# A change to a kernel

A Trainium2 kernel in raw Bass. Each change is traced through the code before it is run; then its result is given, and at the end why.

## The inputs

From the reference program:

~~~python
D_MODEL = 1024
BATCH = 1
SEQ = 256
DEPTH = 2
DEC_BATCH = 8
DEC_SEQ = 8
PAST_LEN = 2048
PAGE_SIZE = 128
MIX_WIDTH = D_MODEL
A_WIDTH = MIX_WIDTH // 2
B_WIDTH = MIX_WIDTH - A_WIDTH
CHUNK_A = 128
A_HEADS = 4
A_HEAD_DIM = A_WIDTH // A_HEADS
B_EXPAND = 128
B_HEADS = B_WIDTH // B_EXPAND
B_DK = B_EXPAND
B_DV = B_WIDTH // B_HEADS
B_QK = B_HEADS * B_DK
CHUNK_B = 64
IN_COLS = 2 * A_WIDTH + 2 * B_QK + 2 * B_WIDTH
SPLITS = [A_WIDTH, 2 * A_WIDTH, 2 * A_WIDTH + B_QK, 2 * A_WIDTH + 2 * B_QK, 2 * A_WIDTH + 2 * B_QK + B_WIDTH]
D_FF = 2816
N_EXPERTS = 8
TOP_K = 2
N_DENSE = (DEPTH + 1) // 2
N_MOE = DEPTH // 2
ALPHA = (2.0 * DEPTH) ** 0.25
BETA = (8.0 * DEPTH) ** -0.25
LN_EPS = 1e-5
RMS_EPS = 1e-6
kernel_name = "hymba_gmlp_hgrn2_deepnorm_adaln_moe_step"
_drawn_inputs = setup_inputs
def setup_inputs(seed: int = 0) -> dict:
    key = jax.random.key(seed)
    ks = jax.random.split(key, 32)
    def nrm(k, shape, scale):
        return jax.random.normal(k, shape, jnp.float32) * scale
    d = D_MODEL
    gate_offset = jnp.concatenate([jnp.zeros((2 * d,), jnp.float32), jnp.ones((d,), jnp.float32),
                                   jnp.zeros((2 * d,), jnp.float32), jnp.ones((d,), jnp.float32)])
    return {
        'x_prompt': nrm(ks[0], (BATCH, SEQ, d), 1.0),
        'x_sample': nrm(ks[1], (DEC_BATCH, DEC_SEQ, d), 1.0),
        'state_hgrn': nrm(ks[2], (DEPTH, DEC_BATCH, B_HEADS, B_DK, B_DV), 0.5),
        'c_prompt': nrm(ks[3], (BATCH, d), 1.0),
        'c_sample': nrm(ks[4], (DEC_BATCH, d), 1.0),
        'w_ada': nrm(ks[5], (DEPTH, d, 6 * d), 0.2 * d ** -0.5),
        'b_ada': nrm(ks[6], (DEPTH, 6 * d), 0.02) + gate_offset,
        'w_in': nrm(ks[7], (DEPTH, d, IN_COLS), d ** -0.5),
        'w_out': nrm(ks[8], (DEPTH, MIX_WIDTH, d), BETA * MIX_WIDTH ** -0.5),
        'a_ln_w': 1.0 + nrm(ks[9], (DEPTH, A_WIDTH), 0.02),
        'a_ln_b': nrm(ks[10], (DEPTH, A_WIDTH), 0.02),
        'a_ws': nrm(ks[11], (DEPTH, A_HEADS, CHUNK_A, CHUNK_A), CHUNK_A ** -0.5),
        'a_bs': 1.0 + nrm(ks[12], (DEPTH, A_HEADS, CHUNK_A), 0.02),
        'lb_logits': nrm(ks[13], (DEPTH, B_QK), 0.5),
        'b_norm_w': 1.0 + nrm(ks[14], (DEPTH, B_DV), 0.02),
        'ln1_w': 1.0 + nrm(ks[15], (DEPTH, d), 0.02),
        'ln1_b': nrm(ks[16], (DEPTH, d), 0.02),
        'ln2_w': 1.0 + nrm(ks[17], (DEPTH, d), 0.02),
        'ln2_b': nrm(ks[18], (DEPTH, d), 0.02),
        'w_ff_gate': nrm(ks[19], (N_DENSE, d, D_FF), d ** -0.5),
        'w_ff_up': nrm(ks[20], (N_DENSE, d, D_FF), d ** -0.5),
        'w_ff_down': nrm(ks[21], (N_DENSE, D_FF, d), BETA * D_FF ** -0.5),
        'w_router': nrm(ks[22], (N_MOE, d, N_EXPERTS), d ** -0.5),
        'e_gate': nrm(ks[23], (N_MOE, N_EXPERTS, d, D_FF), d ** -0.5),
        'e_up': nrm(ks[24], (N_MOE, N_EXPERTS, d, D_FF), d ** -0.5),
        'e_down': nrm(ks[25], (N_MOE, N_EXPERTS, D_FF, d), BETA * D_FF ** -0.5),
    }
def setup_inputs(seed=0):
    import zlib
    import numpy as np
    out = dict(_drawn_inputs(seed))
    spreads = {}
    factors = {'a_ln_w': 8.018, 'a_ln_b': 8.204, 'a_bs': 4.836, 'b_norm_w': 6.038}
    for name, (base, spread) in spreads.items():
        noise = np.random.default_rng([zlib.crc32(name.encode()), seed]).standard_normal(out[name].shape)
        drawn = base * np.exp(spread * noise) if base else spread * noise
        out[name] = __import__('jax').numpy.asarray(drawn.astype(out[name].dtype))
    for name, factor in factors.items():
        out[name] = (out[name] * factor).astype(out[name].dtype)
    return out
~~~

## The kernel

This version passes the check below. Parts that the changes do not touch are left out, as marked.

~~~python
from contextlib import ExitStack
import concourse.bass as bass
from concourse import mybir
ALU = mybir.AluOpType
ACT = mybir.ActivationFunctionType
AX = mybir.AxisListType
F32 = mybir.dt.float32
F32R = mybir.dt.float32r
I32 = mybir.dt.int32
P = 128
class Signal:
    def __init__(self, sem, per=1, base=0):
        self.sem, self.per, self.base = sem, per, base
    def at(self, turn, i=0):
        return turn * self.per + (self.base + i + 1)
def hybrid_trunk(nc, x_prompt, x_sample, state_hgrn, c_prompt, c_sample, w_ada, b_ada, w_in, w_out,
# ... lines 17 to 20 left out
    TP = x_prompt.shape[1]
    NB, DS = x_sample.shape[0], x_sample.shape[1]
    TS = NB * DS
    T = TP + TS
    DEPTH = w_ada.shape[0]
    KD = D // P
    H = a_ws.shape[1]
    AW = H * P
# ... lines 29 to 35 left out
    NT = len(TILES)
# ... lines 37 to 40 left out
    CW = 256
# ... lines 42 to 46 left out
    WIN_ORDER = [6, 7, 4, 5, 8, 9, 2, 3, 0, 1, 10, 11]
    ADA_A = 2 * KD * P // CW
    NADA = 6 * D // CW
    NWIN = len(WIN_ORDER)
# ... lines 51 to 58 left out
    parts = [w // CW for _, w in EB]
# ... lines 60 to 74 left out
    split_keys = [("win", 0, c) for c in WIN_ORDER] + [("wout", 0, c) for c in range(NWO)]
    split_keys += [(k, 0, c) for k, c in FFN_ORDER]
    split_keys += [("win", 1, c) for c in WIN_ORDER] + [("wout", 1, c) for c in range(NWO)]
    split_index = {key: i for i, key in enumerate(split_keys)}
    NSPLIT = len(split_keys)
    NALL = DEPTH * NADA
# ... lines 81 to 87 stand in the diff
    LATE = 4
    NEARLY = NALL - 3 * LATE
    group_ada, n = {}, ADA_A
    for key, cnt_ in GROUPS.items():
        group_ada[key] = list(range(n, n + cnt_))
        n += cnt_
# ... lines 94 to 100 stand in the diff
    for i in range(NWIN, NSPLIT):
        order += [("ada", late[i] + j) for j in range(LATE)] if i in late else []
        order += [("w", i)]
    order += [("ada", i) for i in range(NEARLY + 2 * LATE, NALL)]
    assert LATE == RAW
    assert sorted(i for k, i in order if k == "ada") == list(range(NALL))
    assert sorted(i for k, i in order if k == "w") == list(range(NSPLIT))
    loads, landed, times, holds, ring = [], {}, [0] * (RAW + 2), [None] * (RAW + 2), 0
    for key in order:
        if key[1] < (NWIN if key[0] == "w" else NEARLY):
# ... lines 111 to 119 left out
    assert NR % SPL == 0 and NR % RAW == 0 and all(w % CW == 0 for _, w in EB)
    with ExitStack() as ctx:
        def sb(name, shape, dt=F32, c=ctx):
            return c.enter_context(nc.sbuf_tensor(name, shape, dt))
        def signal(name, per=1, base=0):
            return Signal(ctx.enter_context(nc.semaphore(name)), per, base)
# ... lines 126 to 132 left out
        rep8 = sb("rep8", [DS, TS])
        same_seq = sb("same_seq", [TS, TS])
        in_seq = sb("in_seq", [TS, NB])
        in_half = sb("in_half", [TS, NB // 2])
# ... lines 137 to 140 left out
        vecT = sb("vecT", [P, DEPTH, NV])
        lbv = sb("lbv", [P, DEPTH, 2, H])
        lnA = sb("lnA", [P, DEPTH, 4 * KD])
        fold = sb("fold", [P, KD, NC])
        warm = sb("warm", [P, 1])
# ... lines 146 to 151 stand in the diff
        mixer = ExitStack()
        act_hi = sb("act_hi", [P, KD, T], F32R, c=mixer)
        act_lo = sb("act_lo", [P, KD, T], F32R, c=mixer)
        lvl_mask = sb("lvl_mask", [P, NL - 1, P], c=mixer)
        keep = sb("keep", [P, T], c=mixer)
        with ExitStack() as c1:
            vtok = sb("vtok", [P, NT, AW], c=c1)
            itok = sb("itok", [P, NT, AW], c=c1)
# ... lines 160 to 165 left out
            S = sb("S", [P, H, T], c=c1)
            kdsp = sb("kdsp", [P, SLOT], c=c1)
# ... lines 168 to 173 stand in the diff
            ws = sb("ws", [P, H, P], c=c1)
            wsT = sb("wsT", [P, H, P], c=c1)
            wsS = sb("wsS", [TS, H, TS], c=c1)
# ... lines 177 to 186 left out
        with ExitStack() as c2:
# ... lines 188 to 190 left out
            with ExitStack() as cx:
                sb("lnx_pad", [P, (NT * NE * P - 4 * T)], c=cx)
                lnx = sb("lnx", [P, 4, T], c=cx)
            with ExitStack() as cx:
                ln_rows = sb("ln_rows", [P, 2, D], c=cx)
# ... lines 196 to 206 left out
            before = sb("before", [P, P], c=c2)
# ... lines 208 to 224 left out
        with ExitStack() as c5:
# ... lines 226 to 230 left out
        banks = ctx.enter_context(nc.psum_tensor("bank", [P, 8, 512], F32))
        bank = [banks[:, i, :] for i in range(8)]
# ... lines 233 to 236 left out
        consts = signal("consts")
# ... lines 238 to 244 left out
        lo_ready = signal("lo_ready")
        ada_used = signal("ada_used")
# ... lines 247 to 260 stand in the diff
        ws_masked = signal("ws_masked")
        NEV = 4 * H + 4 * NT
        proj = signal("proj", NEV)
        proj_read = signal("proj_read", NEV)
# ... lines 265 to 269 left out
        E_ready = signal("E_ready", NL)
        Z_ready = signal("Z_ready", NL - 1)
# ... lines 272 to 278 stand in the diff
        kd_ready = signal("kd_ready", NT)
        sp_mm = signal("sp_mm", 2)
# ... lines 281 to 410 left out
        def _(sp):
            def load(key, s, old):
# ... lines 413 to 416 left out
                what = ("ada",) + divmod(key[1], NADA) if key[0] == "ada" else split_keys[key[1]]
                sp.dma_start(slot_as(raw_slot(s), what[0]), chunk_source(*what)).then_inc(raw_in[s].sem, 16)
# ... lines 419 to 423 left out
            sp.dma_start(xtok[0:TS, 2, :], x_sample.rearrange("b s d -> (b s) d")).then_inc(x_in.sem, 16)
            for l in range(DEPTH):
                for src, r0 in ((b_ada, V_ADA), (ln1_w, V_LN1W), (ln1_b, V_LN1B), (ln2_w, V_LN2W),
                                (ln2_b, V_LN2B), (lb_logits, V_LB), (b_norm_w, V_BN)):
                    n = src.shape[1] // P
                    sp.dma_start(vrow[r0:r0 + n, l, :], src[l].rearrange("(r p) -> r p", p=P)).then_inc(rows_in.sem, 16)
# ... lines 430 to 459 left out
        def _(pool):
# ... lines 461 to 466 left out
            link(pool.affine_select(out=ident[:], in_=ident[:], compare_op=ALU.not_equal, fill=1.0, base=0,
                                    pattern=[[-1, P]], channel_multiplier=1))
            pool.memset(cT[:], 0.0).then_inc(consts.sem, 1)
            pool.wait_ge(consts.sem, 1)
            link(pool.memset(ones[:], 1.0))
            link(pool.memset(lvl_mask[:], 0.0))
            for i, h in enumerate(LEVELS):
# ... lines 474 to 476 left out
                link(pool.affine_select(out=right, in_=one, compare_op=ALU.is_ge, fill=0.0, base=0,
                                        pattern=[[-2 * h, nb], [0, h]], channel_multiplier=1))
                link(pool.affine_select(out=right, in_=right, compare_op=ALU.is_ge, fill=0.0, base=h - 1,
                                        pattern=[[2 * h, nb], [0, h]], channel_multiplier=-1))
# ... lines 481 to 487 left out
            link(pool.affine_select(out=in_seq[:], in_=ones[0:TS, 0:NB], compare_op=ALU.is_ge, fill=0.0, base=0,
                                    pattern=[[-DS, NB]], channel_multiplier=1))
            link(pool.affine_select(out=in_seq[:], in_=in_seq[:], compare_op=ALU.is_ge, fill=0.0, base=DS - 1,
                                    pattern=[[DS, NB]], channel_multiplier=-1))
            link(pool.tensor_tensor(in_half[:], in_seq[:, 0:NB // 2], in_seq[:, NB // 2:NB], ALU.add))
            link(pool.affine_select(out=same_seq[:].rearrange("p (b s) -> p b s", s=DS),
                                    in_=in_seq[:].unsqueeze(2).to_broadcast([TS, NB, DS]), compare_op=ALU.is_ge,
                                    fill=0.0, base=0, pattern=[[DS, NB], [1, DS]], channel_multiplier=-1))
            link(pool.affine_select(out=lower_e[:], in_=ones[:, 0:NE * NE].rearrange("p (i j) -> p i j", j=NE),
                                    compare_op=ALU.is_ge, fill=0.0, base=-1, pattern=[[1, NE], [-1, NE]],
                                    channel_multiplier=0))
            link(pool.memset(eps[:, 0:1], LN_EPS))
            link(pool.memset(eps[:, 2:3], 32.0 * 32.0 * LN_EPS))
            pool.memset(eps[:, 1:2], RMS_EPS).then_inc(consts.sem, 1)
            for l in range(DEPTH):
# ... lines 503 to 512 left out
                    state_in(1)
                pool.memset(S[:], 0.0).then_inc(consts.sem, 1)
# ... lines 515 to 520 stand in the diff
                    pool.wait_ge(ada_used.sem, NEARLY)
                    state_in(0)
                    state_in(1)
                pool.wait_ge(vn_ready.sem, vn_ready.at(l))
                pool.dma_start(chunkv_prompt[l, 0], vtok[:, 1, :]).then_inc(cv_out.sem, 16)
                pool.dma_start(chunkv_sample[l].rearrange("b s a -> (b s) a"), vtok[0:TS, 2, :]).then_inc(cv_out.sem, 16)
# ... lines 527 to 535 left out
            pool.wait_ge(sp_out.sem, 16 * DEPTH)
            pool.wait_ge(cv_out.sem, 32 * DEPTH)
# ... lines 538 to 544 stand in the diff
                last = pool.tensor_scalar(xT[:, kk, :], xT[:, kk, :], lnA[:, DEPTH - 1, kk:kk + 1],
                                          lnA[:, DEPTH - 1, KD + kk:KD + kk + 1], ALU.mult, ALU.add)
# ... lines 547 to 551 left out
            pool.dma_start(ln_rows[:, 0, :], ln2_w[DEPTH - 1].partition_broadcast(P)).then_inc(fin_in.sem, 16)
            pool.dma_start(ln_rows[:, 1, :], ln2_b[DEPTH - 1].partition_broadcast(P)).then_inc(fin_in.sem, 16)
# ... lines 554 to 564 left out
        def chunk_end(key):
            kind, l, c = key
            if kind == "win":
                w = WIN_ORDER.index(c)
                tiles = sum(NT if WIN_ORDER[v] // 2 in (1, 4) else 2 for v in range(w + 1))
# ... lines 570 to 572 left out
            if kind == "gate":
                return g_mm.sem, g_mm.at(c, 1)
# ... lines 575 to 583 stand in the diff
        def scatter_bank(e, m):
            return (5, 7, 3, 4, 6)[m % 5] if e == NE - 1 else 0
# ... lines 586 to 590 left out
        NROWS = 7 * DEPTH + 1
# ... lines 592 to 595 left out
        def _(pe):
            def split_mm(out, xh, xl, wh, wl, start, stop, w_moves=False):
                if w_moves:
                    pe.matmul(out, xh, wh, start=start, stop=False)
                    pe.matmul(out, xh, wl, start=False, stop=False)
                    return pe.matmul(out, xl, wh, start=False, stop=stop)
                pe.matmul(out, wh, xh, start=start, stop=False)
                pe.matmul(out, wh, xl, start=False, stop=False)
                return pe.matmul(out, wl, xh, start=False, stop=stop)
            adas = [0]
            def ada(i, turn=True):
# ... lines 607 to 609 left out
                if half == 0 and before_it:
                    pe.wait_ge(ada_sum.sem, before_it[-1] + 1)
# ... lines 612 to 637 left out
            def win_first(l):
                parts_ = [(split_chunk(("win", l, WIN_ORDER[w])), w, m) for w in range(2) for m in range(2)]
                for kk in range(KD):
                    if kk % 2 == 0:
                        pe.wait_ge(h_lo.sem, h_lo.at(l, kk // 2))
# ... lines 643 to 651 left out
            def win_early():
# ... lines 653 to 659 left out
                chunk0 = split_chunk(("win", 0, WIN_ORDER[0]))
                for kk in range(KD // 2):
                    if kk % 2 == 0:
                        pe.wait_ge(h_lo.sem, h_lo.at(0, kk // 2))
# ... lines 664 to 666 left out
                chunk1 = split_chunk(("win", 0, WIN_ORDER[1]))
# ... lines 668 to 673 left out
                for kk in range(KD // 2, KD):
                    if kk % 2 == 0:
                        pe.wait_ge(h_lo.sem, h_lo.at(0, kk // 2))
# ... lines 677 to 679 left out
            def win(l, w):
                wh, wl = split_chunk(("win", l, WIN_ORDER[w]))
# ... lines 682 to 690 stand in the diff
                        else:
                            cols = slice(m * P, (m + 1) * P)
                            last = split_mm(b[:, 0:T], act_hi[:, kk, :], act_lo[:, kk, :],
                                            wh[:, kk, cols], wl[:, kk, cols], kk == 0, kk == KD - 1)
# ... lines 695 to 697 left out
                    if (l, w, m) == (0, NWIN - 1, 0):
                        ada_turn()
# ... lines 700 to 705 stand in the diff
                small = i == NL - 1 or LEVELS[i] < DS
                for t, t0, n in VTILES[:3 if small else 2]:
# ... lines 708 to 754 left out
            pe.wait_ge(consts.sem, 1)
# ... lines 756 to 771 left out
            for l in range(DEPTH):
                for w in range(NWIN):
# ... lines 774 to 777 left out
                    if w == 2:
                        pe.wait_ge(prep_in.sem, 16 * (4 * l + 2))
                        if l:
                            pe.wait_ge(ada_sum.sem, (NALL - LATE) // 2)
# ... lines 782 to 795 left out
                for t, t0, n in VTILES:
                    if t == 2:
                        pe.wait_ge(proj_read.sem, proj_read.at(l, NEV - 1))
# ... lines 799 to 818 left out
                pe.wait_ge(proj_read.sem, proj_read.at(l, NEV - 1))
# ... lines 820 to 860 left out
                def half_out(j, a):
                    wh, wl = split_chunk(("wout", l, j // 2))
# ... lines 863 to 898 left out
                if l == 0:
                    first = [(split_chunk((kind, 0, 0)), b0 + m, done) for kind, b0, done in (("gate", 1, g_mm), ("up", 3, u_mm))
                             for m in range(2)]
                    for kk in range(KD):
                        if kk % 2 == 0:
                            pe.wait_ge(h_lo.sem, h_lo.at(0, 4 + kk // 2))
# ... lines 905 to 912 left out
                    for kind, c in FFN_ORDER[2:]:
                        wh, wl = split_chunk((kind, 0, c))
# ... lines 915 to 956 left out
            for a in range(4):
                pe.wait_ge(hp_ready.sem, hp_ready.at(DEPTH - 1, 4 + a))
                pe.wait_ge(hs_ready.sem, hs_ready.at(DEPTH - 1, 4 + a))
# ... lines 960 to 972 left out
                                     start=True, stop=True)
# ... lines 974 to 980 stand in the diff
                    for r0, r1, _ in rows_of[t]:
# ... lines 982 to 992 left out
            def fill(rd, p, f):
# ... lines 994 to 996 left out
                elif f % 2 == 0:
# ... lines 998 to 1004 left out
                for j in range(2):
                    kk = 2 * f + j
                    rows = [(tok_hi, 0), (tok_hi, 1), (tok_lo, 0), (tok_lo, 1), (tok_hi, 2)]
# ... lines 1008 to 1016 left out
            def gate_up(rd, e, kind, b, part):
                n = NEB * e + b
                wh, wl = slots(rd, e, kind, b, part)
# ... lines 1020 to 1042 left out
            def down(rd, e, b, part):
                wh, wl = slots(rd, e, "down", b, part)
# ... lines 1045 to 1055 left out
            def last_down(rd):
                e, b = NE - 1, NEB - 1
                wh, wl = slots(rd, e, "down", b, 0)
# ... lines 1059 to 1161 left out
        def _(act):
# ... lines 1163 to 1168 left out
            def make_hi(upto):
                while done[0] <= min(upto, NSPLIT - 1):
# ... lines 1171 to 1174 left out
                    act.activation(w_hi[:, i % SPL, :], slot, ACT.Copy).then_inc(hi_ready.sem, 1)
                    done[0] += 1
            def ada_rows(i):
# ... lines 1178 to 1183 left out
                act.activation(ada_wide, bank[ada_bank(p)][:, 0:P], ACT.Copy).then_inc(ada_row.sem, 1)
            def squares(l, i, m):
                if m == 0:
                    act.wait_ge(sh_mm.sem, sh_mm.at(l, i))
                    act.activation(lnx[:, 2, :], sum_banks(i)[0][:, 0:T], ACT.Copy, scale=1.0 / P).then_inc(sh_ready.sem, 1)
# ... lines 1189 to 1193 left out
            def deviation(l, i):
                a = sum_banks(i)[0]
                act.wait_ge(sq_used.sem, sq_used.at(l, KD * i + KD - 1))
                act.activation(lnx[:, 0, :], a[:, 0:T], ACT.Copy).then_inc(stat_act.sem, 1)
# ... lines 1198 to 1202 left out
                act.activation(lnx[:, 3, :], bank[3][:, 0:T], ACT.Copy, scale=LN_SUM).then_inc(stat_act.sem, 1)
                act.wait_ge(stat_mm.sem, stat_mm.at(l, 3 * i + ROOT_ROWS))
                act.activation(nmean.rearrange("p (j t) -> p j t", j=4), banks[:, 1:5, 512 - TQ:512], ACT.Copy).then_inc(stat_act.sem, 1)
            def tokens_high(i):
                half, t = H2[i]
                act.wait_ge(h2_T.sem, i + 1)
                act.activation(tok_hi[:, t, 512 * half:512 * half + 512], bank[1 + i % 4][:, :], ACT.Copy).then_inc(h2_hi.sem, 1)
            def modulated(l, i, out, quarters=range(4)):
                sh, sc = 3 * KD * i, 3 * KD * i + KD
                for a in quarters:
# ... lines 1213 to 1225 left out
                    if (l, i) != (DEPTH - 1, 1):
# ... lines 1227 to 1229 left out
                        act.activation(act_hi[:, ks, :], out[:, ks, :], ACT.Copy).then_inc(h_hi.sem, 1)
                    elif a in (1, 2):
                        ada_rows(NALL - LATE + 2 * a - 1)
            def expert_hi(rd, first, upto):
                for i in range(first, upto + 1):
# ... lines 1235 to 1238 left out
                    act.activation(w_hi[:, (NSPLIT + i) % SPL, :], raw[:, s, :], ACT.Copy).then_inc(hi_ready.sem, 1)
# ... lines 1240 to 1252 left out
            for l in range(DEPTH):
                base = split_index[("win", l, WIN_ORDER[0])]
                if l:
                    modulated(l, 0, hmix)
                    make_hi(base + 2)
                    for i in range(NEARLY + LATE, NEARLY + 2 * LATE):
                        ada_rows(i)
                for w in range(NWIN):
# ... lines 1261 to 1266 stand in the diff
                        evs[0] += 1
# ... lines 1268 to 1274 stand in the diff
                            src = b[:, 0:T]
                            func = {0: ACT.Gelu, 2: ACT.Silu, 3: ACT.Sigmoid, 5: ACT.Silu}[what]
                        act.activation(dst, src, func).then_inc(proj_read.sem, 1)
                        for i in group_ada.get((w, m), []) if l == 0 and w > 1 else []:
                            ada_rows(i)
                    if w == 1:
                        make_hi(base + 3)
# ... lines 1282 to 1287 stand in the diff
                    if w == 3:
                        act.wait_ge(bc_ready.sem, bc_ready.at(l))
                        act.activation(fe[:], bc[:], ACT.Exp).then_inc(eb_ready.sem, 1)
                    if w >= 4 and w - 4 < NL - 1:
                        i = w - 4
                        n = T if LEVELS[i] < DS else TP
                        act.wait_ge(D_ready.sem, D_ready.at(l, i))
                        act.activation(D_[:, :, 0:n], D_[:, :, 0:n], ACT.Exp).then_inc(E_ready.sem, 1)
                    if w == 9:
                        act.wait_ge(v_var.sem, v_var.at(l))
                        act.activation(vmv[:, :, 2], vmv[:, :, 1], ACT.Sqrt, bias=eps[:, 0:1]).then_inc(v_sd.sem, 1)
                act.wait_ge(D_ready.sem, D_ready.at(l, NL - 1))
                act.activation(D_[:], D_[:], ACT.Exp).then_inc(E_ready.sem, 1)
                for t, t0, n in VTILES:
                    act.wait_ge(kd_T.sem, kd_T.at(l, t))
                    act.activation(kd[0:n, t, :], bank[3 + t][0:n, :], ACT.Copy).then_inc(kd_ready.sem, 1)
                act.wait_ge(sp_mm.sem, sp_mm.at(l, 0))
                act.activation(kdsp[:, NT * AW:SLOT], bank[6][:, :], ACT.Copy).then_inc(sp_ready.sem, 1)
                act.wait_ge(mx_read.sem, mx_read.at(l, 2))
                act.activation(act_hi[:, 0:H, :], ug[:, 0:H, :], ACT.Copy).then_inc(mix_hi.sem, 1)
# ... lines 1308 to 1317 left out
                def mixed(t):
                    _, t0, n = VTILES[t]
                    act.wait_ge(ob_ready.sem, ob_ready.at(l, t))
                    act.activation(act_hi[:, H:2 * H, t0:t0 + n], ug[:, H:2 * H, t0:t0 + n], ACT.Copy).then_inc(mix_hi.sem, 1)
# ... lines 1322 to 1348 left out
                if l == 0:
# ... lines 1350 to 1354 left out
                    for c in range(NFC):
# ... lines 1356 to 1364 left out
                        act.activation(dT_hi[c % 2].rearrange("p j t -> p (j t)"), aa[:, :], ACT.Copy).then_inc(a_hi.sem, 1)
# ... lines 1366 to 1372 left out
            act.activation(lgT[:], bank[5][0:NE, 0:T], ACT.Copy).then_inc(rt_row.sem, 1)
# ... lines 1374 to 1385 left out
            act.activation(spread[0:TS, 2, P - TS:P], ident[0:TS, 0:TS], ACT.Copy).then_inc(spread_ready.sem, 1)
            def gathered(rd, p, f):
                act.wait_ge(gx_mm.sem, gx_mm.at(rd, NF * p + f))
                act.activation(xg_hi[p % 2][:, 2 * f:2 * f + 2, :].rearrange("p k s -> p (k s)"),
                               bank[gather_bank(p, f)][:, :], ACT.Copy).then_inc(xg_hi_ready.sem, 1)
# ... lines 1391 to 1400 left out
            def turned(rd, e, b):
# ... lines 1402 to 1406 left out
                act.activation(aT_hi[:].rearrange("p j s -> p (j s)")[:, 0:w], bank[7][:, 0:w], ACT.Copy).then_inc(ea_hi.sem, 1)
# ... lines 1408 to 1416 left out
            def experts(rd):
# ... lines 1418 to 1421 left out
                for e in range(NE):
# ... lines 1423 to 1435 left out
                    for b in range(1, NEB):
# ... lines 1437 to 1449 left out
                        if b == 2:
# ... lines 1451 to 1455 left out
                            act.activation(GT[:, TP:T], bank[0][:, 2 * MW + P - TS:2 * MW + P], ACT.Copy).then_inc(GT_read.sem, 1)
# ... lines 1457 to 1473 left out
            for n in POOL_OUT:
# ... lines 1475 to 1478 left out
                act.activation(xtok[0:nt, t, cols], xtok[0:nt, t, cols], ACT.Copy, scale=fmv[0:nt, t, 3:4]).then_inc(f_by_rs.sem, 1)
        @block.vector
        def _(dve):
# ... lines 1482 to 1532 left out
            def modulate(l, i, out):
# ... lines 1534 to 1540 stand in the diff
                    dve.wait_ge(sp_out.sem, 16 * (l + 1))
                    for s_ in st_out:
                        dve.wait_ge(s_.sem, 16 * (l + 1))
                for a in range(4):
                    ks = slice(2 * a, 2 * a + 2)
                    normalise(l if i else l - 1, 1 - i, a)
                    link(dve.tensor_tensor(samples(out[:, ks, TP:T]), samples(xT[:, ks, TP:T]), per_seq(sc + 2 * a, 2), ALU.mult))
                    dve.tensor_tensor(samples(out[:, ks, TP:T]), samples(out[:, ks, TP:T]), per_seq(sh + 2 * a, 2),
                                      ALU.add).then_inc(hs_ready.sem, 1)
                    if a and (l, i) != (DEPTH - 1, 1):
                        low(a - 1)
                if (l, i) != (DEPTH - 1, 1):
                    low(3)
                if (l, i) == (DEPTH - 1, 1):
                    return
                dve.wait_ge(hp_ready.sem, hp_ready.at(l, 4 * i + 3))
                src, w0 = (l, 0) if i else (l - 1, 2 * KD)
                for kk in range(KD):
                    last = dve.tensor_scalar(xT[:, kk, :], xT[:, kk, :], lnA[:, src, w0 + kk:w0 + kk + 1],
                                             lnA[:, src, w0 + KD + kk:w0 + KD + kk + 1], ALU.mult, ALU.add)
                last.then_inc(x_ready.sem, 1)
                dve.wait_ge(x_ready.sem, x_ready.at(src, 1 - i))
            def modulation(l, part):
                assert (l, part) != (0, 0)
                a, b = ((0, 2 * KD), (2 * KD, NM if l == 0 else 5 * KD), (5 * KD, NM))[part]
                dve.wait_ge(ada_sum.sem, l * (NADA // 2) + b * P // (2 * CW))
# ... lines 1567 to 1573 left out
                src, w0 = (l, V_LN1W) if part else (l - 1, V_LN2W)
                w, b = (vecT[:, src, w0 + KD * j:w0 + KD * (j + 1)].unsqueeze(2).to_broadcast([P, KD, NC]) for j in range(2))
# ... lines 1576 to 1581 left out
            def add_gated(m, b, gt, ready, read):
                dve.scalar_tensor_tensor(xT[:, m, 0:TP], b[:, 0:TP], modT[:, gt + m, 0:1], xT[:, m, 0:TP], ALU.mult, ALU.add)
                tmp = nmean[:, m % 2 * TS:(m % 2 + 1) * TS]
                dve.tensor_tensor(tmp.rearrange("p (b s) -> p b s", s=DS), b[:, TP:T].rearrange("p (b s) -> p b s", s=DS),
                                  modT[:, gt + m, 1:NC].unsqueeze(2).to_broadcast([P, NB, DS]), ALU.mult).then_inc(*read)
                dve.wait_ge(*ready)
                return dve.tensor_tensor(xT[:, m, TP:T], xT[:, m, TP:T], tmp, ALU.add)
            def ada_sums(p):
                c = ada_block(p)
# ... lines 1591 to 1602 stand in the diff
                for j in range(2):
                    m0 = KD * j + 4 * h
# ... lines 1605 to 1611 left out
            def first_samples(a):
                ks = slice(2 * a, 2 * a + 2)
                link(dve.tensor_tensor(samples(hmix[:, ks, TP:T]), samples(xT[:, ks, TP:T]), per_seq(KD + 2 * a, 2), ALU.mult))
                dve.tensor_tensor(samples(hmix[:, ks, TP:T]), samples(hmix[:, ks, TP:T]), per_seq(2 * a, 2),
                                  ALU.add).then_inc(hs_ready.sem, 1)
            def first_low(a):
                ks = slice(2 * a, 2 * a + 2)
                dve.wait_ge(h_hi.sem, h_hi.at(0, a))
                dve.tensor_tensor(act_lo[:, ks, :], hmix[:, ks, :], act_hi[:, ks, :].bitcast(F32),
                                  ALU.subtract).then_inc(h_lo.sem, 1)
            dve.wait_ge(first_T.sem, 1)
            dve.tensor_copy(cT[:, :, 0:NC], bank[3][:, 0:KD * NC].rearrange("p (k c) -> p k c", c=NC)).then_inc(first_read.sem, 1)
            ada_sums(0)
            ada_sums(1)
# ... lines 1626 to 1655 left out
            ada_sums(2)
            ada_sums(3)
# ... lines 1658 to 1663 left out
            for l in range(DEPTH):
                if l:
                    modulate(l, 0, hmix)
                base = split_index[("win", l, WIN_ORDER[0])]
                def take(i):
# ... lines 1669 to 1672 left out
                    for t, t0, n in VTILES[:3 if small else 2]:
                        mask = (ident[0:n, 0:n] if i == NL - 1 else lvl_mask[0:n, i, 0:n]).bitcast(I32)
                        last = dve.copy_predicated(S[0:n, :, t0:t0 + n], mask.unsqueeze(1).to_broadcast([n, H, n]),
# ... lines 1676 to 1681 stand in the diff
                    if w == 1 and l:
                        for p in range((NEARLY + LATE) // 2, (NALL - LATE) // 2):
                            ada_sums(p)
                        modulation(l, 1)
                    if w == 2:
                        dve.wait_ge(proj_read.sem, proj_read.at(l, 3))
# ... lines 1688 to 1692 left out
                    if w == 3:
                        dve.wait_ge(lf_ready.sem, lf_ready.at(l))
                        dve.wait_ge(consts.sem, 3 + l)
                        for h in range(H):
                            last = dve.tensor_tensor_scan(bc[:, h, :], keep[:], fe[:, h, :], 0.0, ALU.mult, ALU.add)
                        last.then_inc(bc_ready.sem, 1)
# ... lines 1699 to 1710 stand in the diff
                        i = w - 4
                        hb = LEVELS[i]
                        n = T if hb < DS else TP
                        if i:
                            dve.wait_ge(Z_ready.sem, Z_ready.at(l, i - 1))
                        b4, d4 = blocks(bc, n, hb), blocks(D_, n, hb)
# ... lines 1717 to 1724 stand in the diff
                            dve.wait_ge(lvl_done.sem, lvl_done.at(l, i - 1))
                        dve.wait_ge(proj_read.sem, proj_read.at(l, 7))
                        e4, z4 = blocks(D_, n, hb), blocks(Z, n, hb)
                        dve.tensor_tensor(z4[:, :, :, 0:hb], e4[:, :, :, 0:hb], blocks(k, n, hb)[:, :, :, 0:hb], ALU.mult)
                        dve.tensor_tensor(z4[:, :, :, hb:2 * hb], e4[:, :, :, hb:2 * hb], blocks(q, n, hb)[:, :, :, hb:2 * hb],
# ... lines 1730 to 1735 stand in the diff
                        link(last)
                        for t, t0, n in VTILES:
# ... lines 1738 to 1744 stand in the diff
                        t, t0, n = VTILES[w - 9]
                        link(dve.tensor_scalar(vtok[0:n, t, :], vtok[0:n, t, :], vmv[0:n, t, 0:1], vmv[0:n, t, 3:4],
                                               ALU.subtract, ALU.mult))
                        link(dve.tensor_tensor(vtok[0:n, t, :], vtok[0:n, t, :], lnw[0:n, :], ALU.mult))
                        last = dve.tensor_tensor(vtok[0:n, t, :], vtok[0:n, t, :], lnb[0:n, :], ALU.add)
# ... lines 1750 to 1752 left out
                for h in range(H):
                    for s0, s1, j in ((0, TP, P), (TP, T, DS)):
# ... lines 1755 to 1763 left out
                dve.tensor_tensor(q[:, :, 0:TP], q[:, :, 0:TP], fe[:, :, 0:TP], ALU.mult)
                dve.wait_ge(qs_zero.sem, l + 1)
                dve.tensor_tensor(bc[:].rearrange("p h (b x) -> p h b x", x=40)[:, :, :, 0:DS],
                                  q[:, :, TP:T].rearrange("p h (b s) -> p h b s", s=DS),
                                  fe[:, :, TP:T].rearrange("p h (b s) -> p h b s", s=DS), ALU.mult)
# ... lines 1769 to 1774 left out
                def expand(h):
# ... lines 1776 to 1778 left out
                    dve.tensor_tensor(iexp[h % 2], itok[0:TS, 2, hs].unsqueeze(1).to_broadcast([TS, NB // 2, P]),
                                      in_half[:].unsqueeze(2).to_broadcast([TS, NB // 2, P]), ALU.mult).then_inc(ix_ready.sem, 1)
# ... lines 1781 to 1802 left out
                def low_b(t):
                    _, t0, n = VTILES[t]
                    dve.wait_ge(mix_hi.sem, mix_hi.at(l, 1 + t))
                    dve.tensor_tensor(act_lo[:, H:2 * H, t0:t0 + n], ug[:, H:2 * H, t0:t0 + n],
                                      act_hi[:, H:2 * H, t0:t0 + n].bitcast(F32), ALU.subtract).then_inc(mix_lo.sem, 1)
# ... lines 1808 to 2016 left out
            def scattered(rd, e, m):
                dve.wait_ge(sc_mm.sem, sc_mm.at(rd, KD * e + m))
                b = bank[scatter_bank(e, m)]
                if e == NE - 1:
# ... lines 2021 to 2024 left out
                    if m % 4 == 3:
                        ks = slice(m - 3, m + 1)
                        dve.wait_ge(sc_read.sem, sc_read.at(rd, KD * e + m))
                        dve.tensor_tensor(xT[:, ks, TP:T], xT[:, ks, TP:T], accT[:, ks, TP:T], ALU.add).then_inc(x_added.sem, 4)
# ... lines 2029 to 2033 left out
            def flush_prompt(rd, ms):
                dve.wait_ge(x_ready.sem, x_ready.at(DEPTH - 1, 0))
# ... lines 2036 to 2039 left out
            def flush_samples(rd):
# ... lines 2041 to 2043 left out
                dve.tensor_tensor(xT[:, :, TP:T], xT[:, :, TP:T], accT[:, :, TP:T], ALU.add).then_inc(flushed.sem, 1)
# ... lines 2045 to 2177 left out
~~~

## The check

Each version is built for the chip and then run in the instruction-level simulator with its race detector on. The run must end, and the outputs must be finite and agree with the reference within bounds. A version can fail by a data race, a semaphore race, a deadlock, NaN or inf, wrong values, a read of memory that it has not written, or a refusal by the build. The simulator fills memory that was never written with NaN and refuses most reads of bytes that still belong to an earlier tile.

## Change 1, to the kernel above

~~~diff
--- before.py
+++ after.py
@@ -81,7 +81,7 @@
     GROUPS = {}
     for w in range(2, NWIN - 1):
         tok = WIN_ORDER[w] // 2 in (1, 4)
-        if w in (4, 6, 8, 9, 10):
+        if w == 2 or 4 <= w < 8:
             GROUPS.update({(w, 0): 2, (w, 2 if tok else 1): 2})
         else:
             GROUPS.update({(w, 1): 2})
@@ -94,7 +94,7 @@
     assert n == NEARLY
     order = [("ada", i) for i in range(4)] + [("w", 0), ("ada", 4), ("ada", 5), ("w", 1), ("ada", 6), ("ada", 7)]
     order += [("w", 2), ("ada", 8), ("w", 3), ("ada", 9), ("ada", 10), ("w", 4), ("ada", 11)]
-    held = {12: (5, 6), 14: (7,), 16: (8,), 20: (9,), 22: (10,), 26: (11,)}
+    held = {12: (5, 6), 16: (7,), 20: (8,), 22: (9,), 26: (10,), 30: (11,)}
     for i in range(12, NEARLY):
         order += [("w", w) for w in held.get(i, ())] + [("ada", i)]
     late = {split_index["gate", 0, 1]: NEARLY, split_index["win", 1, WIN_ORDER[2]]: NEARLY + LATE}
@@ -146,6 +146,7 @@
         modT = sb("modT", [P, NM, NC])
         wide = sb("wide", [P, 2 * CW])
         nmean = wide[:, 0:T]
+        low_rows = wide[0:TS, 0:CW]
         w_rt = sb("w_rt", [P, KD, NE])
         V_ADA, V_LN1W, V_LN1B, V_LN2W, V_LN2B = 0, NM, NM + KD, NM + 2 * KD, NM + 3 * KD
         V_LB, V_BN = NM + 4 * KD, NM + 4 * KD + H
@@ -168,6 +169,8 @@
             kd = kdsp[:, 0:NT * AW].rearrange("p (t n) -> p t n", n=AW)
             stp = kdsp[:, NT * AW:SLOT].rearrange("p (h v) -> p h v", v=P)
             st = sb("st", [P, 2, NB, P], c=c1)
+            with ExitStack() as cx:
+                stack_r = sb("stack", [P, KD, 2 * TS], F32R, c=cx)
             lnwb = sb("lnwb", [P, 2, AW], c=c1)
             lnw, lnb = lnwb[:, 0, :], lnwb[:, 1, :]
             iexp = [lnwb[0:TS, i, :].rearrange("p (b v) -> p b v", v=P) for i in range(2)]
@@ -247,14 +250,14 @@
         ada_row = signal("ada_row")
         ada_T = signal("ada_T")
         ada_sum = signal("ada_sum")
-        order_ready = signal("order_ready")
+        tok_sum = signal("tok_sum", 4)
         mod_read = signal("mod_read", 2, base=1)
         dve_link = signal("dve_link")
         act_link = signal("act_link")
         pool_link = signal("pool_link")
         hp_ready = signal("hp_ready", 8)
         hs_ready = signal("hs_ready", 8)
-        h_hi = signal("h_hi", 8)
+        h_hi = signal("h_hi", 9)
         h_lo = signal("h_lo", 8)
         ws_T = signal("ws_T", 2)
         ws_read = signal("ws_read", 2)
@@ -272,7 +275,7 @@
         lvl_done = signal("lvl_done", NL)
         P_read = signal("P_read", NL)
         v_var = signal("v_var")
-        v_sd = signal("v_sd")
+        v_sd = signal("v_sd", 2)
         vn_ready = signal("vn_ready")
         qk_ready = signal("qk_ready")
         kd_T = signal("kd_T", NT)
@@ -515,6 +518,7 @@
                 pool.wait_ge(ws_read.sem, ws_read.at(l, 0))
                 pool.affine_select(out=wsT[:], in_=wsT[:], compare_op=ALU.is_ge, fill=0.0, base=0,
                                    pattern=[[0, H], [1, P]], channel_multiplier=-1).then_inc(ws_masked.sem, 1)
+                pool.wait_ge(proj_read.sem, proj_read.at(l, 8 + 4 * NT - 1))
                 pool.dma_start(lnw, a_ln_w[l].partition_broadcast(P)).then_inc(prep_in.sem, 16)
                 pool.dma_start(lnb, a_ln_b[l].partition_broadcast(P)).then_inc(prep_in.sem, 16)
                 if l == 0:
@@ -538,7 +542,7 @@
             for h in range(H):
                 pool.wait_ge(st_out[h].sem, 16 * DEPTH)
             pool.affine_select(out=before[:], in_=ones[:], compare_op=ALU.is_ge, fill=0.0, base=-1,
-                               pattern=[[1, P]], channel_multiplier=-1).then_inc(order_ready.sem, 1)
+                               pattern=[[1, P]], channel_multiplier=-1).then_inc(consts.sem, 1)
             pool.wait_ge(hs_ready.sem, hs_ready.at(DEPTH - 1, 7))
             pool.wait_ge(hp_ready.sem, hp_ready.at(DEPTH - 1, 7))
             for kk in range(KD):
@@ -575,9 +579,9 @@
             if kind == "up":
                 return u_mm.sem, u_mm.at(c, 1)
             return d_mm.sem, d_mm.at(c, KD - 1)
-        ADA_BANKS = (6, 7, 6, 7, 4, 5, 6, 5, 6, 7, 5, 6, 7, 6, 7, 6, 7, 6)
+        ADA_BANKS = (6, 7, 6, 7, 4, 5, 6, 4, 5, 6, 7, 5, 6, 7, 6, 7, 6, 7)
         FREE_7 = ADA_BANKS.index(7, ADA_A // 2)
-        assert len(ADA_BANKS) == NEARLY // 2 and FREE_7 == group_ada[6, 0][0] // 2
+        assert len(ADA_BANKS) == NEARLY // 2 and FREE_7 == group_ada[5, 2][0] // 2
         def ada_bank(p):
             return ADA_BANKS[p] if p < NEARLY // 2 else (5, 6, 7)[p % 3]
         ada_wide = wide[:, 2 * CW - P:2 * CW]
@@ -682,9 +686,17 @@
                 tok = WIN_ORDER[w] // 2 in (1, 4)
                 for m in range(NT if tok else 2):
                     pe.wait_ge(proj_read.sem, n_proj[0] - 1)
+                    if w == 4 and m == 2:
+                        pe.wait_ge(h_hi.sem, h_hi.at(l, 4))
                     b = proj_bank(n_proj[0])
                     for kk in range(KD):
-                        if tok:
+                        if tok and m == 2:
+                            if kk:
+                                pe.matmul(b[0:TS, 0:CW], act_hi[:, kk, TP:T], wl[:, kk, :], start=False, stop=False)
+                            last = pe.matmul(b[:, 0:CW], stack_r[:, kk, :], wh[:, kk, :], start=(kk == 0), stop=(kk == KD - 1))
+                            if kk == 0:
+                                pe.matmul(b[0:TS, 0:CW], act_hi[:, kk, TP:T], wl[:, kk, :], start=False, stop=False)
+                        elif tok:
                             t0, n = TILES[m]
                             last = split_mm(b[0:n, 0:CW], act_hi[:, kk, t0:t0 + n], act_lo[:, kk, t0:t0 + n],
                                             wh[:, kk, :], wl[:, kk, :], kk == 0, kk == KD - 1, w_moves=True)
@@ -700,6 +712,8 @@
             def level(l, i):
                 if i < NL - 1:
                     pe.wait_ge(Z_ready.sem, Z_ready.at(l, i))
+                if (l, i) == (0, 0):
+                    pe.wait_ge(ada_sum.sem, 8)
                 if i:
                     pe.wait_ge(P_read.sem, P_read.at(l, i - 1))
                 a, b = (Z, Z) if i < NL - 1 else (k, q)
@@ -974,7 +988,7 @@
             last.then_inc(rt_T.sem, 1)
             def places():
                 pe.wait_ge(sel_ready.sem, 1)
-                pe.wait_ge(order_ready.sem, 1)
+                pe.wait_ge(consts.sem, 3 + DEPTH)
                 for t, t0, n in VTILES:
                     for u in range(t):
                         pe.matmul(bank[6][:, t * NE:(t + 1) * NE], ones[:], sel[:, u, :], start=(u == 0), stop=False)
@@ -1261,6 +1275,9 @@
                     if w != 1:
                         make_hi(min(base + w + 2, base + NWIN - 1))
                     what, half = WIN_ORDER[w] // 2, WIN_ORDER[w] % 2
+                    if w == 8:
+                        act.wait_ge(tok_sum.sem, tok_sum.at(l, 3))
+                        act.activation(vtok[0:TS, 2, :], vtok[0:TS, 2, :], ACT.Gelu).then_inc(v_sd.sem, 1)
                     for m in range(NT if what in (1, 4) else 2):
                         act.wait_ge(proj.sem, evs[0] + 1)
                         b = bank[1 + evs[0] % NEV if evs[0] % NEV < 4 else 1 + evs[0] % 2]
@@ -1268,7 +1285,11 @@
                         if what in (1, 4):
                             t0, n = TILES[m]
                             dst = (vtok if what == 1 else itok)[0:n, m, half * CW:(half + 1) * CW]
-                            src, func = b[0:n, 0:CW], ACT.Gelu if what == 1 else ACT.Copy
+                            src, func = b[0:n, 0:CW], ACT.Gelu if what == 1 and m < 2 else ACT.Copy
+                            if m == 2:
+                                if w > 4:
+                                    act.wait_ge(tok_sum.sem, tok_sum.at(l, w - 5))
+                                act.activation(low_rows, b[TS:2 * TS, 0:CW], ACT.Copy)
                         else:
                             t = 2 * half + m
                             dst = {0: ug[:, t, :], 2: q[:, t, :], 3: fe[:, t, :], 5: ug[:, H + t, :]}[what]
@@ -1282,6 +1303,10 @@
                     if w == 2:
                         act.wait_ge(ws_T.sem, ws_T.at(l, 0))
                         act.activation(wsT[:].rearrange("p h t -> p (h t)"), bank[7][:, :], ACT.Copy).then_inc(ws_read.sem, 1)
+                    if w == 1:
+                        act.wait_ge(h_lo.sem, h_lo.at(l, 3))
+                        act.activation(stack_r[:, :, 0:TS], act_hi[:, :, TP:T], ACT.Copy)
+                        act.activation(stack_r[:, :, TS:2 * TS], act_lo[:, :, TP:T], ACT.Copy).then_inc(h_hi.sem, 1)
                     if w == 2:
                         act.wait_ge(fg_ready.sem, fg_ready.at(l))
                         act.activation(fe[:], fe[:], ACT.Ln).then_inc(lf_ready.sem, 1)
@@ -1534,7 +1559,7 @@
                 sh, sc = 3 * KD * i, 3 * KD * i + KD
                 def low(a):
                     ks = slice(2 * a, 2 * a + 2)
-                    dve.wait_ge(h_hi.sem, h_hi.at(l, 4 * i + a))
+                    dve.wait_ge(h_hi.sem, h_hi.at(l, 5 * i + a))
                     dve.tensor_tensor(act_lo[:, ks, :], out[:, ks, :], act_hi[:, ks, :].bitcast(F32),
                                       ALU.subtract).then_inc(h_lo.sem, 1)
                 if i:
@@ -1591,12 +1616,9 @@
                 dve.wait_ge(ada_T.sem, p + 1)
                 dve.tensor_copy(bank[0][:, 4 * NC * c:4 * NC * (c + 1)].rearrange("p (m c) -> p m c", c=NC),
                                 bank[ada_bank(p)][:, P:2 * P].rearrange("p (m c) -> p m c", m=4)[:, :, 0:NC]).then_inc(ada_sum.sem, 1)
-            def ada_turned(l, w):
-                turns = [(w - 1, 1), (w - 1, 2), (w, 0)] if l == 0 else []
-                for p in [i // 2 - 1 for g in turns for i in group_ada.get(g, []) if i % 2 == 0 and i > ADA_A]:
+            def ada_turned(l, turns):
+                for p in [i // 2 - 1 for g in turns if l == 0 for i in group_ada.get(g, []) if i % 2 == 0 and i > ADA_A]:
                     ada_sums(p)
-                if (l, w) == (0, NWIN - 1):
-                    ada_sums(NEARLY // 2 - 1)
             def first_modulation(h):
                 ks, n = slice(4 * h, 4 * h + 4), 4 * NC
                 dve.wait_ge(ada_sum.sem, 2 * h + 2)
@@ -1676,6 +1698,7 @@
                                                    bank[3 + t][0:n, :].rearrange("p (h t) -> p h t", h=H)[:, :, 0:n])
                     last.then_inc(P_read.sem, 1)
                 for w in range(NWIN):
+                    ada_turned(l, [(w - 1, 1), (w - 1, 2)])
                     make_lo(min(base + w + 2, base + NWIN - 1))
                     if w == 0 and l == 0:
                         link(dve.tensor_scalar(xT[:], xT[:], ALPHA, None, ALU.mult))
@@ -1699,12 +1722,17 @@
                         dve.wait_ge(bc_ready.sem, bc_ready.at(l))
                     if w >= 6:
                         take(w - 6)
+                    if 5 <= w < 9:
+                        dve.wait_ge(proj_read.sem, proj_read.at(l, 10 + NT * (w - 5)))
+                        c = WIN_ORDER[w - 1]
+                        rows = (vtok if c // 2 == 1 else itok)[0:TS, 2, c % 2 * CW:(c % 2 + 1) * CW]
+                        dve.tensor_tensor(rows, rows, low_rows, ALU.add).then_inc(tok_sum.sem, 1)
                     if w == 5:
                         dve.wait_ge(ws_T.sem, ws_T.at(l, 1))
                         dve.tensor_tensor(wsS[:], bank[7][0:TS, 0:H * TS].rearrange("p (h t) -> p h t", h=H),
                                           same_seq[:].unsqueeze(1).to_broadcast([TS, H, TS]), ALU.mult).then_inc(ws_read.sem, 1)
-                    if w == NWIN - 1:
-                        ada_turned(l, w)
+                    if (l, w) == (0, NWIN - 1):
+                        ada_sums(NEARLY // 2 - 1)
                     def blocks(ap, n, hb):
                         return ap[:, :, 0:n].rearrange("p h (b j) -> p h b j", j=2 * hb)
                     if w >= 4 and w - 4 < NL - 1:
@@ -1717,8 +1745,8 @@
                         mid = b4[:, :, :, hb - 1:hb].to_broadcast([P, H, n // (2 * hb), hb])
                         dve.tensor_tensor(d4[:, :, :, 0:hb], mid, b4[:, :, :, 0:hb], ALU.subtract)
                         dve.tensor_tensor(d4[:, :, :, hb:2 * hb], b4[:, :, :, hb:2 * hb], mid, ALU.subtract).then_inc(D_ready.sem, 1)
-                        ada_turned(l, w)
-                        if l == 0 and w == 8:
+                        ada_turned(l, [(w, 0)])
+                        if l == 0 and w == 7:
                             modulation(0, 1)
                         dve.wait_ge(E_ready.sem, E_ready.at(l, i))
                         if i:
@@ -1730,6 +1758,7 @@
                                           ALU.mult).then_inc(Z_ready.sem, 1)
                     if w == 8:
                         dve.wait_ge(proj_read.sem, proj_read.at(l, 8 + 2 * NT + 2 * NT - 1))
+                        dve.wait_ge(v_sd.sem, v_sd.at(l, 0))
                         link(dve.memset(vmv[:], 1.0))
                         for t, t0, n in VTILES:
                             last = dve.bn_stats(vstat[0:n, t, :], vtok[0:n, t, :])
@@ -1738,7 +1767,7 @@
                             last = dve.bn_aggr(vmv[0:n, t, 0:2], vstat[0:n, t, :])
                         last.then_inc(v_var.sem, 1)
                     if w == 9:
-                        dve.wait_ge(v_sd.sem, v_sd.at(l))
+                        dve.wait_ge(v_sd.sem, v_sd.at(l, 1))
                         dve.wait_ge(prep_in.sem, 16 * 4 * (l + 1))
                         link(dve.reciprocal(vmv[:, :, 3], vmv[:, :, 2]))
                     if w in (9, 10, 11):
~~~

### Trace

1. The hunks, in order.
- `GROUPS`: two ada groups for w = 2 and 4..7, one for 3, 8, 9, 10.
- `held`: load order of w7..w11.
- `low_rows = wide[0:TS, 0:CW]` is added.
- `stack_r` [128, 8, 128] F32R is added under `lnwb`.
- `order_ready` is dropped in favour of `consts`. `tok_sum` is added (4 per layer), `h_hi` goes 8→9, `v_sd` 1→2.
- Pool: a `proj_read` wait before the `lnw`/`lnb` loads, and `before` now increments `consts`.
- `ADA_BANKS` and the `FREE_7` assert change.
- PE: m == 2 of the token chunks uses `stack_r`; `level(0, 0)` waits for `ada_sum` 8; `places` waits on `consts`.
- ACT: late Gelu at w == 8, `low_rows` copy, stack copies at w == 1.
- DVE: `low` index 5*i+a, `ada_turned` takes a list, the adds into `vtok`/`itok`, `modulation(0, 1)` at w == 7, the `v_sd` waits.

2. Build asserts. ADA_A = 2·8·128/256 = 8, NALL = 48, NEARLY = 36. New groups: (2,0) 8,9; (2,1) 10,11; (3,1) 12,13; (4,0) 14; (4,2) 16; (5,0) 18; (5,2) 20; (6,0) 22; (6,2) 24; (7,0) 26; (7,2) 28; (8,1) 30; (9,1) 32; (10,1) 34,35. The end is n = 36. `ADA_BANKS` has 18 entries, the first 7 from index 4 on is at 10, and 20//2 = 10. Both asserts hold.

3. DVE sums take p = i//2 - 1. w=3 sums p4; w=4 p5 then p6; w=5 p7, p8; w=6 p9, p10; w=7 p11, p12; w=8 p13; w=9 p14; w=10 p15; w=11 p16 then p17. Each is taken once, in order. `modulation(0, 1)` needs 48·128/512 = 12 sums and 13 are done. `ada_block` is left out.

4. Space. `stack_r` is 8·128·4 = 4096 bytes per partition, and `lnwb` is 2·512·4 = 4096. It opens and closes just before `lnwb`, so both share those bytes. Does the `lnw` load overwrite the stack while PE reads it? The new wait is `proj_read.at(l, 8 + 4 * NT - 1)`, index 19, which is (w=7, m=2), the last reader's result. That closes it. At l = 1 the ACT copy waits for `h_lo.at(l, 3)`, which follows layer 0's mixer.

5. Stack matmul. `stack_r[:, kk, :]` gives 128 output rows × 256 fp32, half a bank. At kk = 0 the start matmul comes first and `wl` follows; for kk = 1..7 `wl` precedes the stack matmul, which carries stop at kk = 7. The start clears all four quadrants, as the Trainium skill's PSUM page has it. Rows 0..63 hold hi·wh + hi·wl and rows 64..127 lo·wh. The sum equals the old three-term product. PE waits for `h_hi.at(l, 4)`, the fifth increment, on the second stack copy.

6. `h_hi` counts per layer: 4 + 1 + 4 = 9. `low` for i = 1 waits for indices 5..8, which matches.

7. `low_rows`. ACT writes it before the activation that increments `proj_read`. DVE at w = 5 waits for index 10 = (4, 2); at w = 8 for 19. ACT's next write waits for `tok_sum.at(l, w - 5)`. `ada_wide` is columns 384..511 against 0..255, so they are disjoint. Gelu waits for `tok_sum` 3 and DVE statistics wait for `v_sd.at(l, 0)`. PE's later sample-tile work waits for `proj_read` index 27, issued by ACT after its `tok_sum` wait, so it sees the added rows.

8. `consts`: cT 1, eps 2, S 3 and 4, `before` 5 = 3 + DEPTH. All printed increments come from Pool.

9. Deadlock. ACT (6,2) waits for `tok_sum` 1, behind DVE `take(0)`, which needs level 0 on PE; PE needs nothing from ACT (6,2) before it. p14 at (7,2) reuses bank 6 and needs p12's sum, which is DVE w=7 after `take(1)`. p10 on bank 7 at (5,2) presumably needs the `ws_read` of DVE w=5, so the second ws product must precede `win(5)`. That placement is left out. With a six-slot ring, a20, a24, a26, a30 follow w7, w8, w9, w10, all converted by then; the ring code is left out.

10. Bank 4 against the levels. p7 uses bank 4 and is summed at DVE w=5, after `Z_ready` 0. The new `pe.wait_ge(ada_sum.sem, 8)` covers p0..p7. p8 and p11 on bank 5 are summed before the `Z_ready` of the first level that touches the sample tile, if `LEVELS` descends; that line is left out.

11. Bank 4 against the projections. `1 + evs[0] % NEV if evs[0] % NEV < 4` puts event 3 (w=1, m=1) in bank 4, read by ACT. p4 also uses bank 4. Formerly its products belonged to (2,1): event 5 runs behind `pe.wait_ge(proj_read.sem, n_proj[0] - 1)` = 4, so event 3 had been read. Now they belong to (2,0): event 4 waits only for 3, which covers events 0, 1 and 2. Is there another wait between?
- Chunk 2's high part is made at ACT w=0 and its low part at DVE w=0, both ahead of event 3's read.
- `ada(8)` looks at `before_it`, the previous ada user of the bank, and p4 is the first on bank 4.
- The turn of p3 belongs to the early part, since `ada_sums(3)` precedes the loop.
- `prep_in` is a DMA count.

None of these implies event 3's read. The ada matmul can therefore write bank 4 while ACT reads it. The Trainium skill's PSUM page has a TensorE write and a ScalarE read on one bank and quadrant as a collision, at any addresses. The middle of `ada` and the call site in `win` are left out, so a wait there is not excluded.

12. Ranking. Counts, space and arithmetic close. The open fault is the bank 4 overlap of ACT's read of event 3 with p4's matmul, met early in layer 0; next is a possible stall at (5,2) on bank 7. The forecast is a data race on PSUM bank 4, held with moderate confidence because of the left-out lines.

Verdict before the run: it fails with a data race (chance of passing: 46 in 100).

### Result

The version failed with a data race.

~~~text
PsumBankConflict: PSUM bank conflict (core 0): PE WRITE(bank) and the earlier Activation READ(bank) both use PSUM bank 4, partitions 0-31, and nothing orders them: the earlier instruction is Activation instruction #25 and engine PE is only synchronized with Activation instructions through #24.
Prior Instruction I-12110 : ACT Activation wait:S[proj]>=4 out=[dt.float32@fe_set+960:[[1280, 128], [1, 320]]] in=[dt.float32@bank_set+2048:[[4096, 128], [1, 320]], 0, 1, 0] func=ActivationFunctionType.Sigmoid  update:S[proj_read]++1
Current Instruction I-1882 :  PE Matmult wait:S[raw_in2]>=48 out=[dt.float32@bank_set+2048:[[4096, 32], [1, 128]]] in=[dt.float32@raw_ring_set+4096:[[8192, 128], [1, 128]], dt.float32@cT_set:[[256, 128], [1, 32]]] start_tensor_calc=True stop_tensor_calc=False tile_size=(128, 32) tile_position=(0, 0) 
~~~

## Trying a fix

Step 11 found this: I-12110 is event 3's Sigmoid read, Activation #25, incrementing `proj_read`; I-1882 is p4's PE product at (2,0), ordered through #24. Exchanging the banks of p4 and p5 keeps both groups and puts bank 4 behind event 5's wait.

~~~diff
--- before.py
+++ after.py
@@ -580,5 +580,5 @@
                 return u_mm.sem, u_mm.at(c, 1)
             return d_mm.sem, d_mm.at(c, KD - 1)
-        ADA_BANKS = (6, 7, 6, 7, 4, 5, 6, 4, 5, 6, 7, 5, 6, 7, 6, 7, 6, 7)
+        ADA_BANKS = (6, 7, 6, 7, 5, 4, 6, 4, 5, 6, 7, 5, 6, 7, 6, 7, 6, 7)
         FREE_7 = ADA_BANKS.index(7, ADA_A // 2)
         assert len(ADA_BANKS) == NEARLY // 2 and FREE_7 == group_ada[5, 2][0] // 2
~~~

At (2,1) PE has waited for `proj_read` 4, so p5 finds bank 4 read. Bank 5 lies outside projection banks 1 to 4. The asserts still give 18 and 10; p7 now waits for p5's sum, taken at the top of DVE w=4. Startup uses of bank 5 likely finished earlier. A hidden second fault, such as bank 7 at (5,2), remains the main risk. Chance of passing: 63 in 100.

The patched version passed the check.

The run confirms that exchanging the two `ADA_BANKS` entries clears bank 4 and that the check meets no second fault, bank 7 at (5,2) included; the patched version was not run on a chip. The patch cures the fault and gives up no part of the change. That p7 waits for p5's sum, and that startup has left bank 5, rested on left-out lines of `ada` and the start.

## Why change 1 failed

The deciding rule comes from the Trainium skill's PSUM page: a TensorE write and a ScalarE read that use one bank and quadrant at the same time collide, which raises an error and mostly gives the reader wrong data. Before the change `ADA_BANKS[4]` was 4 as well; the old `GROUPS` kept p4 at (2,1), behind a wait that counts event 3. A chip overlapping them is harmed (not run).

The trace in hindsight. The forecast was right, and step 11 decided it. Step 9 rested on left-out code: the place of the second ws product, and a six-slot ring. Taken as a plain rotation, that ring would put `ada(8)`, the twelfth load, in slot 5, while the message shows `raw_in2`, so the loads do not follow a plain rotation in the printed order, and the pairs that step 9 named (a20 after w7 and so on) are not borne out. Step 6's count of nine holds for layer 0 only: in the last layer the second modulation does not increment `h_hi`, and no wait needs it to. Step 10 assumed that `LEVELS` descends, and step 11 rested on the unseen body of `ada`; the message settles that no wait there or at the call site counts event 3's read. The possible stall at (5,2) on bank 7 is the same in the patched version, which ran to the end, so that doubt closes for the simulator.

To carry over. When work on a PSUM bank moves earlier, recount the waits it now stands behind against every earlier read or write of that bank and quadrant by another engine; a running count such as `n_proj[0] - 1` covers one event fewer for each event that the work moves forward.
